# A change to a kernel

A Trainium2 kernel in Tile for eight cores. Each change is traced through the code before it is run; then its result is given, and at the end why.

## The inputs

From the reference program:

~~~python
D_MODEL = 1024
BATCH = 1
SEQ = 1024
DEPTH = 1
HEAD_DIM = 64
ROT_DIM = HEAD_DIM // 4
ROPE_THETA = 500000.0
NSA_HEADS = 8
NSA_KV_GROUPS = 2
NSA_HPG = NSA_HEADS // NSA_KV_GROUPS
CMP_BLOCK = 32
CMP_STRIDE = 16
CMP_HIDDEN = 256
SLC_BLOCK = 64
SLC_TOPK = 16
WINDOW = 512
NSA_QBLOCK = 64
FORCED_SCORE = 1e4
HGRN_HEADS = 4
HGRN_DK = 64
HGRN_DV = 64
HGRN_CHUNK = 64
MEM_HEADS = 4
MEM_TOKENS = 256
NSA_WIDTH = NSA_HEADS * HEAD_DIM
NSA_KV_WIDTH = NSA_KV_GROUPS * HEAD_DIM
HGRN_WIDTH = HGRN_HEADS * HGRN_DK
MEM_WIDTH = MEM_HEADS * HEAD_DIM
MIX_WIDTH = NSA_WIDTH + HGRN_WIDTH + MEM_WIDTH
IN_SIZES = (NSA_WIDTH, NSA_KV_WIDTH, NSA_KV_WIDTH, NSA_KV_WIDTH, NSA_KV_WIDTH, NSA_KV_WIDTH, NSA_KV_WIDTH,
            3 * NSA_HEADS, HGRN_WIDTH, HGRN_WIDTH, HGRN_WIDTH, HGRN_WIDTH, MEM_WIDTH)
IN_WIDTH = sum(IN_SIZES)
D_FF = 2816
EPS = 1e-6
MASK_VALUE = -1e30
kernel_name = "hybrid_nsa_hgrn2_memory_macaron"
~~~

The reference program's inputs, by name, type and shape, before any split over the cores:

~~~text
x: bfloat16 [1, 1024, 1024]
mem: bfloat16 [1, 256, 1024]
ffn1_norm: bfloat16 [1, 1024]
ffn1_w_gate: bfloat16 [1, 1024, 2816]
ffn1_w_up: bfloat16 [1, 1024, 2816]
ffn1_w_down: bfloat16 [1, 2816, 1024]
mix_norm: bfloat16 [1, 1024]
w_in: bfloat16 [1, 1024, 2584]
w_out: bfloat16 [1, 1024, 1024]
nsa_q_norm: bfloat16 [1, 64]
nsa_k_norm: bfloat16 [1, 64]
cmp_pos_k: bfloat16 [1, 32, 64]
cmp_w1_k: bfloat16 [1, 2048, 256]
cmp_w2_k: bfloat16 [1, 256, 64]
cmp_pos_v: bfloat16 [1, 32, 64]
cmp_w1_v: bfloat16 [1, 2048, 256]
cmp_w2_v: bfloat16 [1, 256, 64]
nsa_out_norm: bfloat16 [1, 512]
hgrn_lb_logits: bfloat16 [2, 256]
hgrn_out_norm: bfloat16 [1, 256]
mem_norm: bfloat16 [1, 1024]
mem_w_k: bfloat16 [1, 1024, 256]
mem_w_v: bfloat16 [1, 1024, 256]
mem_q_norm: bfloat16 [1, 64]
mem_k_norm: bfloat16 [1, 64]
mem_out_norm: bfloat16 [1, 256]
ffn2_norm: bfloat16 [1, 1024]
ffn2_w_gate: bfloat16 [1, 1024, 2816]
ffn2_w_up: bfloat16 [1, 1024, 2816]
ffn2_w_down: bfloat16 [1, 2816, 1024]
~~~

## The kernel

This version passes the check below. Parts that the changes do not touch are left out, as marked.

~~~python
from contextlib import ExitStack
import numpy as np
import ml_dtypes
import concourse.bass as bass
from concourse import mybir
F32 = mybir.dt.float32
F16 = mybir.dt.float16
BF16 = mybir.dt.bfloat16
U16 = mybir.dt.uint16
ACT = mybir.ActivationFunctionType
ALU = mybir.AluOpType
AX = mybir.AxisListType
# ... lines 13 to 20 left out
C_T, C_S, PW2 = 0, 128, 388
# ... lines 22 to 28 left out
def _consts():
# ... lines 30 to 34 left out
    id16 = np.eye(128, dtype=np.float16)
# ... lines 36 to 66 left out
    fix = np.concatenate([_u16(id16), _u16(masks), hm, _u16(d16)], axis=1)
# ... lines 68 to 74 left out
def _body(tc, nc, ins, outs, es):
# ... lines 76 to 82 left out
    V, S, G, T = nc.vector, nc.scalar, nc.gpsimd, nc.tensor
# ... lines 84 to 94 left out
    id16 = fix[:, 0:128].bitcast(F16)
# ... lines 96 to 139 left out
    zwm = cp.tile([128, 512], F16, name="zer")
    zer = zwm[:, 0:260]
# ... lines 142 to 146 left out
    def rstd_of(dst, ss, n):
        S.activation(dst, ss, ACT.Ln, bias=epsb[:dst.shape[0], 0:1], scale=1.0 / n)
        S.activation(dst, dst, ACT.Exp, scale=-0.5)
# ... lines 150 to 152 left out
    def sumsq_v(dst, src, n):
        junk = a2.tile([128, D], BF16, name="junkv", tag="sq", bufs=1)
        V.tensor_tensor_reduce(out=junk[:, :n], in0=src, in1=src, scale=1.0, scalar=0.0, op0=ALU.mult, op1=ALU.add, accum_out=dst)
# ... lines 156 to 158 left out
    def x_stat(hf):
# ... lines 160 to 163 left out
        for t in range(4):
            V.tensor_scalar(dgx[:, 4 * hf + t, :], id16, ssx[hf][:, t:t + 1], None, ALU.mult)
    def x_T(hf):
        sl = slice(4 * hf, 4 * hf + 4)
        for k in range(8):
# ... lines 169 to 173 left out
            else:
                S.activation(hTa[:, k, sl, :], pt[:], ACT.Copy, scale=gains[:, k:k + 1])
    FT = [(0, 128), (128, 128), (256, 96)]
    aT1 = ep.tile([128, 3, 8, 128], F16, name="aT1")
    def up_mm(hf, fi):
        sl = slice(4 * hf, 4 * hf + 4)
# ... lines 180 to 185 left out
    def up_act(hf, fi, pg, pu):
        sl = slice(4 * hf, 4 * hf + 4)
# ... lines 188 to 229 left out
    w1, w2, pos = {}, {}, {}
    for a in "kv":
        w1[a] = chunk()[:].rearrange("p a b -> p (a b)").rearrange("p (k f) -> p k f", f=256)
        nc.sync.dma_start(out=w1[a], in_=ins["cmp_w1_" + a][0].rearrange("(k p) f -> p k f", p=128))
# ... lines 234 to 239 left out
    for t in (ksa, kwa):
        G.memset(t[64:128].rearrange("p a b c -> p (a b c)"), 0.0)
        G.memset(t[64:68].rearrange("p a b c -> p (a b c)"), 1.0)
# ... lines 243 to 249 left out
    for t in (qA, qS, qW):
        G.memset(t[64:128].rearrange("p a b -> p (a b)"), 0.0)
        G.memset(t[96:97].rearrange("p a b -> p (a b)"), BIG)
    vm = op.tile([128, 2, 4, 65], F16, name="vm")
    G.memset(vm[:, :, :, 64:65], 1.0)
    def scaled_T(src, r, mul, gcol, dst, ks, evac=("V", "A")):
        dg = a2.tile([128, 128], F16, name="dg")
        V.tensor_scalar(dg[:], id16, r, mul, ALU.mult, ALU.mult)
        plain_T(src, dg[:], gcol, dst, ks, evac)
    def plain_T(src, dg, gcol, dst, ks, evac=("V", "A")):
        ks = list(ks)
        for i in range(0, len(ks), 4):
# ... lines 262 to 266 left out
            if evac[(i // 4) % len(evac)] == "V":
                V.tensor_tensor(dst[:, kk[0]:kk[0] + n, :], pt[:, :n, :], gains[:, gcol + kk[0]:gcol + kk[0] + n].unsqueeze(2).to_broadcast([128, n, 128]), ALU.mult)
            else:
                for j, k in enumerate(kk):
                    S.activation(dst[:, k, :], pt[:, j, :], ACT.Copy, scale=gains[:, gcol + k:gcol + k + 1])
# ... lines 272 to 276 left out
    def rope_to(dst, src, nh):
        t = a2.tile([128, 2, 8, 16], F32, name="ropet")
        bc = lambda a: a.unsqueeze(1).to_broadcast([128, nh, a.shape[1]])
# ... lines 280 to 282 left out
        V.tensor_tensor(dst[:, :, 0:16], t[:, 0, :nh, :], t[:, 1, :nh, :], ALU.add)
# ... lines 284 to 291 left out
    def head_fin(sq):
        n = sq.shape[1]
        ss = a2.tile([128, 8], F32, name="hss", bufs=4)
        V.tensor_reduce(ss[:, :n], sq, AX.X, ALU.add)
        rstd_of(ss[:, :n], ss[:, :n], 64)
        return ss[:, :n]
    def hg(j, n):
        return hgain[:, j:j + 1, :].to_broadcast([128, n, 64])
    def bch(r, n):
        return r.unsqueeze(2).to_broadcast([128, n, 64])
    def sigmoid(dst, src):
        S.activation(dst, src, ACT.Relu, bias=c80[:, 0:1])
        S.activation(dst, dst, ACT.Exp, bias=c80[:, 0:1], scale=-1.0)
        S.activation(dst, dst, ACT.Ln, bias=one1[:, 0:1])
        S.activation(dst, dst, ACT.Exp, scale=-1.0)
    def sig_steps(pairs):
        for i in range(4):
            for dst, src in pairs:
                if i == 0:
                    S.activation(dst, src, ACT.Relu, bias=c80[:, 0:1])
                elif i == 1:
                    S.activation(dst, dst, ACT.Exp, bias=c80[:, 0:1], scale=-1.0)
                elif i == 2:
                    S.activation(dst, dst, ACT.Ln, bias=one1[:, 0:1])
                else:
                    S.activation(dst, dst, ACT.Exp, scale=-1.0)
# ... lines 318 to 333 left out
    def down(c0, w):
        pt = piece(part, c0, w)
        m = 512 // w
        for t in range(0, 8, m):
            po = bank([128, m, w])
            for j in range(m):
                for fi, (f0, fw) in enumerate(FT):
                    T.matmul(po[:, j, :], aT1[:fw, fi, t + j, :], wd[:fw, fi, c0:c0 + w], start=fi == 0, stop=fi == 2)
            evac(pt[:, t:t + m, :], po[:])
# ... lines 343 to 347 left out
    def x1_piece(i, c0, w):
        acc = bank([128, 512])
        rc = piece(rcv, c0, w)
        for r in range(8):
            T.matmul(acc[:, :w], id16, rc[:, r, :], start=r == 0, stop=r == 7)
        cs = slice(c0, c0 + w)
        V.scalar_tensor_tensor(x1[:, cs], acc[:, :w], 0.5 / ASC, xo[:, cs], ALU.mult, ALU.add)
        sumsq(ss1[:, i:i + 1], x1[:, cs], w)
        V.tensor_scalar(x1s[:, cs], x1[:, cs], ASC, None, ALU.mult)
    kmT = op.tile([64, 4, 256], F16, name="kmT")
    ssm = op.tile([128, 2], F32, name="ssm")
    for t in range(2):
        sumsq(ssm[:, t:t + 1], memx[:, t, :], D)
    rstd_of(ssm[:], ssm[:], D)
    down(*PIECES[0])
    for t in range(2):
        scaled_T(memx[:, t, :], ssm[:, t:t + 1], 1.0, 24, memh[:, :, t * 128:(t + 1) * 128], range(8))
    down(*PIECES[1])
    down(*PIECES[2])
    def mem_mm(t):
        pk = bank([128, 2, 4, 64])
        for c, wt in enumerate((w_mk, w_mv)):
            for k in range(8):
                T.matmul(pk[:, c].rearrange("p a b -> p (a b)"), memh[:, k, t * 128:(t + 1) * 128], wt[:, k, :], start=k == 0, stop=k == 7)
        return pk
    def mem_post(t, pk):
        sq = head_sq([pk[:, 0]])
        S.copy(vm[:, t, :, 0:64], pk[:, 1])
        kmf = a2.tile([128, 4, 64], F32, name="kmf")
        V.tensor_tensor(kmf[:], pk[:, 0], hg(3, 4), ALU.mult)
        rm = head_fin(sq)
        kmn = a2.tile([128, 4, 64], F16, name="kmn")
        V.tensor_tensor(kmn[:], kmf[:], bch(rm, 4), ALU.mult)
        return kmn
    def mem_T(t, kmn):
        ptm = bank([64, 4, 128], F16)
        for h in range(4):
            T.transpose(ptm[:, h, :], kmn[:, h, :], id16)
        S.copy(kmT[:, :, t * 128:(t + 1) * 128], ptm[:])
    lbt = op.tile([128, 4], F32, name="lbt")
    V.tensor_tensor(lbt[:, 0:2], gains[:, 40:42], gains[:, 42:44], ALU.subtract)
    sigmoid(lbt[:, 0:2], lbt[:, 0:2])
    V.tensor_scalar(lbt[:, 2:4], lbt[:, 0:2], -1.0, 1.0, ALU.mult, ALU.add)
# ... lines 391 to 397 stand in the diff
    x1_piece(0, *PIECES[0])
    pk1 = mem_mm(1)
    x1_piece(1, *PIECES[1])
    x1_piece(2, *PIECES[2])
    es1.close()
    es2 = ExitStack()
    ap = es2.enter_context(tc.sbuf_pool(name="act", bufs=1, reuse_waits="tile"))
    def sum_rstd(ss, n, d):
        r = a2.tile([128, 1], F32, name="r1")
        V.tensor_reduce(r[:], ss[:, 0:n], AX.X, ALU.add)
        rstd_of(r[:], r[:], d)
        return r
    hT = ap.tile([128, 8, 128], F16, name="hT", tag="hT")
    r1 = sum_rstd(ss1, 3, D)
    mem_T(0, kmn0)
    warm(6)
    scaled_T(x1s, r1[:, 0:1], 1.0 / ASC, 8, hT, range(8))
    LAT, LATP = 0.14, 0.2
    ENG = {"V": V, "S": S, "G": G}
    steps, tl = [], {}
    s2bufs = 7
    CAP = {"bank": 8, "s2": s2bufs, "P": 6}
    def newtile(key, pool):
        if pool == "bank":
            tl[key] = bank([128, 512])
        elif pool == "P":
            tl[key] = a2.tile([128, 4, 128], F16, name="P", tag="P", bufs=CAP["P"])
        else:
            tl[key] = ap.tile([128, 512], F32, name="s2", tag="s2", bufs=s2bufs)
    def op_(eng, dur, fn, r="", w="", al="", lat=0.0, pri=0.0):
        durs = dict(zip(eng, dur)) if isinstance(dur, tuple) else {eng: dur}
        al = [tuple(a.split(":")) if ":" in a else (a, "bank") for a in al.split()]
        steps.append(dict(durs=durs, fn=fn, r=r.split(), w=w.split(), al=al, lat=lat, pri=pri))
    def run_steps(pre):
        n = len(steps)
        deps = [dict() for _ in range(n)]
# ... lines 434 to 468 left out
        for i in range(n - 1, -1, -1):
            rank[i] = mind[i] + steps[i]["lat"] + max([0.0] + [rank[j] + LAT for j in succ[i]])
# ... lines 471 to 479 left out
        while left_n:
# ... lines 481 to 516 left out
            done[i], eng_of[i] = st + d + steps[i]["lat"], e
# ... lines 518 to 527 left out
        for st, i, e, gap in order:
# ... lines 529 to 531 left out
            if e == "T" and gap > 0.6 and s["al"] and s["al"][0][1] == "bank":
                warm(min(8, int((gap - 0.1) / 0.27)), tl[s["al"][0][0]])
            s["fn"](ENG.get(e))
        return max(t for t in done)
    def cpy(e, dst, src):
        if e is S:
            S.copy(dst, src)
        else:
            e.tensor_copy(dst, src)
    def vw(key, h=None, parts=slice(0, 128), n=512, dt=F32):
        t = tl[key][parts]
        if len(t.shape) == 3:
            t = t.rearrange("p a b -> p (a b)")
        if dt != F32:
            t = t.bitcast(dt)
        t = t[:, :n]
        return t if h is None else t.rearrange("p (h d) -> p h d", h=h)
    def small(name, w):
        return ap.tile([128, w], F32, name=name)
    def step_proj(key, wt, w, dur):
        def f(e):
            for k in range(8):
                T.matmul(tl[key][:, :w], hT[:, k, :], wt[:, k, :w], start=k == 0, stop=k == 7)
# ... lines 555 to 562 left out
    G.memset(vpay[:, :, 64:65], 1.0)
    G.memset(ev1r[:, 0:4, :], 0)
# ... lines 565 to 567 left out
    rk = small("rk", 4)
# ... lines 569 to 571 left out
    kv3 = lambda: vw("kv", 8)
    kw3 = lambda: vw("kw", 4, n=256)
    step_proj("kv", w_kv, 512, 2.15)
    op_("S", .2, lambda e: S.activation(vw("sqk", 8)[:, 0:2, :], kv3()[:, 4:6, :], ACT.Square), r="kv", w="sqk", al="sqk:s2")
    op_("V", .2, lambda e: V.tensor_tensor(kn[:, :, 0, :], kv3()[:, 4:6, :], hg(1, 2), ALU.mult), r="kv", w="kn0")
    step_proj("kw", w_kw, 280, 1.2)
    op_("S", .2, lambda e: S.activation(vw("sqk", 8)[:, 2:4, :], kw3()[:, 0:2, :], ACT.Square), r="kw sqk", w="sqk1")
    op_("V", .2, lambda e: V.tensor_tensor(kn[:, :, 1, :], kw3()[:, 0:2, :], hg(1, 2), ALU.mult), r="kw", w="kn1")
    op_("V", .34, lambda e: V.tensor_reduce(rk[:], vw("sqk", 8)[:, 0:4, :], AX.X, ALU.add), r="sqk sqk1", w="rk")
# ... lines 581 to 583 left out
    op_("V", .34, lambda e: V.tensor_tensor(kr[:], kn[:], rk[:].rearrange("p (b g) -> p g b", b=2).unsqueeze(3).to_broadcast([128, 2, 2, 64]), ALU.mult), r="kn rk kn0 kn1", w="kr")
    def f_ptk(e):
        for g in range(2):
            T.transpose(vw("ptk", 2, n=256, dt=F16)[:, g, :], kr[:, g].rearrange("p b d -> p (b d)"), id16)
    op_("T", .14, f_ptk, r="kr", w="ptk", al="ptk")
    op_("V", .2, lambda e: V.tensor_copy(kpay, vw("ptk", 2, n=256, dt=F16)), r="ptk", w="kpay")
    op_("SV", (.16, .2), lambda e: cpy(e, vpay[:, 0:2, 0:64], kv3()[:, 6:8, :]), r="kv", w="vp0")
    op_("SV", (.16, .2), lambda e: cpy(e, vpay[:, 2:4, 0:64], kw3()[:, 2:4, :]), r="kw", w="vp1")
    def f_ag1(e):
        with tc.collective(replica_groups=GROUPS, shared_outs=[ev1r[:, 4:12, :]], sems=1) as cc:
            (recv,) = cc.sems
            inc = cc.remote_dma_broadcast_einops(ev1r[:, 4:12, :], pay1r[:], remote_sem=recv, repeat="R p f -> S p R f")
            cc.wait_inc(recv, inc, acquire=[ev1r[:, 4:12, :]])
    op_("G", .2, f_ag1, r="kpay vp0 vp1", w="ev1", lat=3.7)
    op_("V", .14, lambda e: V.tensor_copy(ksa[0:64, :, 0, :], kpay[0:64]), r="kpay", w="ksao")
    op_("V", .14, lambda e: V.tensor_copy(kwa[0:64, :, 0, :], kpay[64:128]), r="kpay", w="kwao")
    qn_ = lambda: vw("qn", 8)
    rq = small("rq", 8)
    qr = ap.tile([128, 8, 64], F16, name="qr")
    qa3 = lambda: vw("qa", 8)
    step_proj("qa", w_qa, 512, 2.15)
    op_("S", .48, lambda e: S.activation(vw("sqq"), vw("qa"), ACT.Square), r="qa", w="sqq", al="sqq:s2")
    op_("V", .6, lambda e: V.tensor_tensor(qn_(), qa3(), hg(0, 8), ALU.mult), r="qa", w="qn", al="qn:s2")
    op_("V", .6, lambda e: V.tensor_reduce(rq[:], vw("sqq", 8), AX.X, ALU.add), r="sqq", w="rq")
    step_rstd(rq[:], "rq", 64)
    op_("V", .75, lambda e: rope_to(qn_(), qn_(), 8), r="qn", w="qn")
    op_("V", .6, lambda e: V.tensor_tensor(qr[:], qn_(), bch(rq[:], 8), ALU.mult), r="qn rq", w="qr")
    def f_ptq(e):
        for h in range(8):
            T.transpose(vw("ptq", 8, slice(0, 64), 1024, F16)[:, h, :], qr[:, h, :], id16)
    op_("T", .55, f_ptq, r="qr", w="ptq", al="ptq")
    for g in range(2):
        hs = slice(4 * g, 4 * g + 4)
        op_("SV", (.48, .34), lambda e, hs=hs: cpy(e, qA[0:64, hs, :], vw("ptq", 8, slice(0, 64), 1024, F16)[:, hs, :]), r="ptq", w="qA%d" % g)
    for g in range(2):
        hs = slice(4 * g, 4 * g + 4)
        op_("GV", (.55, .2), lambda e, hs=hs: cpy(e, qS[0:64, hs], qA[0:64, hs]), r="qA%d" % g, w="qS%d" % g)
# ... lines 621 to 627 stand in the diff
    def f_ptc(e):
# ... lines 629 to 654 stand in the diff
    qh = ap.tile([128, 2, 128], F32, name="qh")
    E = ap.tile([128, 7, 256], F32, name="E", tag="E")
    Z = ap.tile([128, 7, 256], BF16, name="Z", tag="Z")
    vh = ap.tile([128, 4, 64], F16, name="vh")
    gh = ap.tile([128, 256], F32, name="gh")
    keT = ap.tile([128, 2, 128], BF16, name="keT")
    q2 = qh[:].rearrange("p a t -> p (a t)")
    k2 = kh[:].rearrange("p a t -> p (a t)")
    b = E[:, 5, :]
    def f_qf(e):
        for j in range(4):
            for k in range(8):
                T.matmul(vw("qf", 4)[:, j, :], w_qf[:, k, j * 128:(j + 1) * 128], hT[:, k, :], start=k == 0, stop=k == 7)
    op_("T", 2.15, f_qf, w="qf", al="qf")
    op_("S", .57, lambda e: S.activation(vw("sgf"), vw("qf"), ACT.Relu, bias=c80[:, 0:1]), r="qf", w="sgf", al="sgf:s2")
    op_("S", .52, lambda e: S.activation(vw("sgf"), vw("sgf"), ACT.Exp, bias=c80[:, 0:1], scale=-1.0), r="sgf", w="sgf")
    op_("S", .61, lambda e: S.activation(vw("sgf"), vw("sgf"), ACT.Ln, bias=one1[:, 0:1]), r="sgf", w="sgf")
    op_("S", .52, lambda e: S.activation(vw("sgf"), vw("sgf"), ACT.Exp, scale=-1.0), r="sgf", w="sgf")
    def f_fg(e):
        for p in range(2):
            V.tensor_scalar(fg[:, p, :], vw("sgf", 4)[:, 2 + p, :], lbt[:, 2 + p:3 + p], lbt[:, p:p + 1], ALU.mult, ALU.add)
    op_("V", .26, f_fg, r="sgf", w="fg")
    op_("S", .31, lambda e: S.activation(lf[:], fg[:], ACT.Ln), r="fg", w="lf")
    op_("V", .2, lambda e: V.tensor_scalar(kh[:], fg[:], -1.0, 1.0, ALU.mult, ALU.add), r="fg", w="kh")
    def f_scan(e):
        for p in range(2):
            V.tensor_tensor_scan(E[:, 5, p * 128:(p + 1) * 128], ones[:], lf[:, p, :], 0.0, ALU.mult, ALU.add)
    op_("V", .64, f_scan, r="lf", w="E5")
    bvw = lambda L: b.rearrange("p (n l) -> p n l", l=L)
    op_("V", .34, lambda e: V.tensor_tensor(E[:, 6, :].rearrange("p (n l) -> p n l", l=128), bvw(128)[:, :, 127:128].to_broadcast([128, 2, 128]), bvw(128), ALU.subtract), r="E5", w="E6")
    Ex = lambda: vw("Ex", 2)
    op_("S", .52, lambda e: S.activation(Ex(), E[:, 5:7, :], ACT.Exp), r="E5 E6", w="Ex", al="Ex:s2")
    op_("VG", (.34, .68), lambda e: e.tensor_tensor(Z[:, 6, :], Ex()[:, 1, :], k2, ALU.mult), r="Ex kh", w="Z6")
    def f_pke(e):
        for p in range(2):
            T.transpose(vw("pke", 2, n=256, dt=BF16)[:, p, :], Z[:, 6, p * 128:(p + 1) * 128], idb)
    op_("T", .14, f_pke, r="Z6", w="pke", al="pke")
    op_("SV", (.26, .2), lambda e: cpy(e, keT[:], vw("pke", 2, n=256, dt=BF16)), r="pke", w="keT")
    step_proj("ig", w_ig, 512, 2.15)
    op_("SV", (.26, .34), lambda e: cpy(e, vh[:], vw("ig", n=256).rearrange("p (h d) -> p h d", d=64)), r="ig", w="vh")
    op_("SV", (.26, .34), lambda e: cpy(e, gh[:], vw("ig")[:, 256:512]), r="ig", w="gh")
    def f_pst(e):
        pst = vw("pst", 2, n=128)
        for hd in range(4):
            p, hh = hd // 2, hd % 2
            T.matmul(pst[hh * 64:hh * 64 + 64, p, :], keT[:, p, hh * 64:hh * 64 + 64], vh[:, hd, :], start=True, stop=True)
    op_("T", .14, f_pst, r="keT vh", w="pst", al="pst")
    stp = pay2[:, C_S:C_S + 260].bitcast(F32)
    op_("SV", (.08, .08), lambda e: cpy(e, stp[:, 128:130], Ex()[:, 0, :].rearrange("p (a t) -> p a t", a=2)[:, :, 127]), r="Ex", w="p2e")
    op_("SV", (.16, .2), lambda e: cpy(e, stp[:, 0:128], vw("pst", n=128)), r="pst", w="p2s")
    ev2r = ap.tile([128, 8, PW2], U16, name="every2")
    ev2 = ev2r[:].bitcast(F16)
    def f_ag2(e):
        with tc.collective(replica_groups=GROUPS, shared_outs=[ev2r[:]], sems=1) as cc:
# ... lines 709 to 715 stand in the diff
        f0 = 0
        for n in (4, 4, 4, 4, 4, 2):
            w = n * 128
            for nm in ("gate", "up"):
                yield ("u", n, ins["ffn2_w_" + nm][0][:, f0:f0 + w].rearrange("(k p) f -> p k f", p=128), w, 8)
            f0 += w
        for c in range(2):
            for f in (0, 8, 16):
                n = min(8, 22 - f)
                yield ("d", n, ins["ffn2_w_down"][0][f * 128:(f + n) * 128, c * 512:(c + 1) * 512].rearrange("(k p) d -> p k d", p=128), 512, n)
    pieces2 = list(ffn2_pieces())
    def load2(n, pool, tag):
        while n and len(tiles2) < len(pieces2):
            kind, m, src, w, k = pieces2[len(tiles2)]
            t = pool.tile([128, 8, 512], BF16, name=tag, tag=tag)
            nc.sync.dma_start(out=t[:, :k, :w], in_=src)
            tiles2.append(t)
            n -= 1
    def f_late(e):
        nc.sync.dma_start(out=gate[:], in_=ev2r[0:1, 7, 0:8])
        for c in range(2):
            t = chunk()
            nc.sync.dma_start(out=t[:], in_=ins["w_out"][0][:, c * 512:(c + 1) * 512].rearrange("(k p) f -> p k f", p=128))
            w_o.append(t)
        load2(7, wp, "wchunk")
    op_("S", .07, lambda e: S.copy(gf, vw("kw", n=280)[:, 256:280]), r="kw", w="gf0")
    def step_sig(dst, src, al, dur, k0, k1):
        op_("S", dur, lambda e: S.activation(dst(), src(), ACT.Relu, bias=c80[:, 0:1]), r=k0, w=k1, al=al)
        op_("S", dur, lambda e: S.activation(dst(), dst(), ACT.Exp, bias=c80[:, 0:1], scale=-1.0), r=k1, w=k1)
        op_("S", dur, lambda e: S.activation(dst(), dst(), ACT.Ln, bias=one1[:, 0:1]), r=k1, w=k1)
        op_("S", dur, lambda e: S.activation(dst(), dst(), ACT.Exp, scale=-1.0), r=k1, w=k1)
    step_sig(lambda: gf, lambda: gf, "", .21, "gf0", "gf")
    step_sig(lambda: vw("sgg", n=256), lambda: gh[:], "sgg:s2", .4, "gh", "sgg")
    op_("GV", (.68, .34), lambda e: e.tensor_tensor(gh[:], gh[:], vw("sgg", n=256), ALU.mult), r="gh sgg", w="gh")
    kmn1 = ap.tile([128, 4, 64], F16, name="kmn1")
    kmf = ap.tile([128, 4, 64], F32, name="kmf1")
    rkm, rqm = small("rkm", 4), small("rqm", 4)
# ... lines 753 to 762 left out
    tl["pk1"] = pk1
    pkf = lambda c: pk1[:, c]
    op_("S", .26, lambda e: S.activation(vw("sqkm", 8)[:, 0:4, :], pkf(0), ACT.Square), r="pk1", w="sqkm", al="sqkm:s2")
    op_("SV", (.26, .34), lambda e: cpy(e, vm[:, 1, :, 0:64], pkf(1)), r="pk1", w="vm1")
    op_("V", .34, lambda e: V.tensor_tensor(kmf[:], pkf(0), hg(3, 4), ALU.mult), r="pk1", w="kmf")
    op_("V", .34, lambda e: V.tensor_reduce(rkm[:], vw("sqkm", 8)[:, 0:4, :], AX.X, ALU.add), r="sqkm", w="rkm")
    step_rstd(rkm[:], "rkm", 64)
    op_("VG", (.34, .68), lambda e: e.tensor_tensor(kmn1[:], kmf[:], bch(rkm[:], 4), ALU.mult), r="kmf rkm", w="kmn1")
    def f_T4(key, src, i):
        def f(e):
            for h in range(4):
                T.transpose(vw(key, 4, slice(0, 64), 512, F16)[:, h, :], src[:, h, :], id16)
        return f
    op_("T", .27, f_T4("ptkm", kmn1, id16), r="kmn1", w="ptkm", al="ptkm")
    op_("SV", (.48, .34), lambda e: cpy(e, kmT[:, :, 128:256], vw("ptkm", 4, slice(0, 64), 512, F16)), r="ptkm", w="kmT1")
    step_proj("qm", w_qm, 256, 1.1)
    op_("S", .26, lambda e: S.activation(vw("sqm", n=256), vw("qm", n=256), ACT.Square), r="qm", w="sqm", al="sqm:s2")
    op_("V", .34, lambda e: V.tensor_tensor(qmf[:], vw("qm", 4, n=256), hg(2, 4), ALU.mult), r="qm", w="qmf")
    op_("V", .34, lambda e: V.tensor_reduce(rqm[:], vw("sqm", 4, n=256), AX.X, ALU.add), r="sqm", w="rqm")
    step_rstd(rqm[:], "rqm", 64)
    op_("VG", (.34, .68), lambda e: e.tensor_tensor(qmn[:], qmf[:], bch(rqm[:], 4), ALU.mult), r="qmf rqm", w="qmn")
    op_("T", .27, f_T4("ptqm", qmn, id16), r="qmn", w="ptqm", al="ptqm")
    op_("SV", (.48, .34), lambda e: cpy(e, qmT[:], vw("ptqm", 4, slice(0, 64), 512, F16)), r="ptqm", w="qmT")
    for hp in range(2):
        k = "psm%d" % hp
        def f_s(e, k=k, hp=hp):
            for j in range(2):
                T.matmul(vw(k, 2)[:, j, :], qmT[:, hp * 2 + j, :], kmT[:, hp * 2 + j, :], start=True, stop=True)
        op_("T", .27, f_s, r="qmT kmT1", w=k, al=k)
        op_("V", .6, lambda e, k=k, hp=hp: V.tensor_reduce(nmm[:, hp * 2:hp * 2 + 2], vw(k, 2), AX.X, ALU.max, negate=True), r=k, w="nmm%d" % hp)
        for j in range(2):
            op_("S", .36, lambda e, k=k, h=hp * 2 + j, j=j: S.activation(pm()[:, h, :], vw(k, 2)[:, j, :], ACT.Exp, bias=nmm[:, h:h + 1]), r=k + " nmm%d" % hp + (" pm" if hp + j else ""), w="pm" if hp + j == 0 else "pm%d" % (2 * hp + j), al="" if hp + j else "pm:s2")
    def f_ptp(e):
        for j in range(8):
            T.transpose(vw("ptp", 8, n=1024, dt=F16)[:, j, :], pm()[:, j // 2, (j % 2) * 128:(j % 2) * 128 + 128], id16)
    op_("T", .55, f_ptp, r="pm pm1 pm2 pm3", w="ptp", al="ptp")
    op_("SV", (.9, .62), lambda e: cpy(e, pmT(), vw("ptp", 8, n=1024, dt=F16)), r="ptp", w="pmT", al="pmT:s2")
# ... lines 800 to 804 left out
    rlm = small("rlm", 4)
# ... lines 806 to 814 left out
    op_("V", .17, lambda e: V.tensor_scalar(dgm[:], id16, ssy[:, 1:2], None, ALU.mult), r="ssym", w="dgm")
    def step_mT(key, ks, dg, r, w):
# ... lines 817 to 821 left out
        op_("V", .17 * n, lambda e: V.tensor_tensor(mT[:, k0:k0 + n, :], vw(key, 4)[:, :n, :], gains[:, 32 + k0:32 + k0 + n].unsqueeze(2).to_broadcast([128, n, 128]), ALU.mult), r=key, w=w)
# ... lines 823 to 830 left out
    def bc4(m):
        return m.unsqueeze(1).to_broadcast([128, 4, 128])
    for g in range(2):
        op_("VG", (.55, .9), lambda e, g=g: cpy(e, ksa[0:64, g, 1:8, :], evk[0:64, g, 0:7]), r="ev1", w="ksa%d" % g)
        def f_gw(e, g=g):
            cpy(e, kwa[0:64, g, 1:4, :], wk[:, g, 1:4, :])
            cpy(e, kwa[0:64, g, 4, :], wk[:, g, 0, :])
        op_("G", .7, f_gw, r="ev1", w="kwa%d" % g)
        if g == 0:
            op_("G", .57, lambda e: cpy(e, vwin[:].rearrange("p r g d -> p r (g d)"), wsl[:, :, C_V + 130:C_V + 260]), r="ev1", w="vwin")
    def vsl(g, j):
        return vpay[:, g, :] if j == 0 else every1[:, 3 + j, C_V + g * 65:C_V + g * 65 + 65]
    def vwn(g, j):
        return vpay[:, 2 + g, :] if j == 0 else vwin[:, j if j < 4 else 0, g, :]
    def step_masked(key, mask, g, kt, j0, dst, r, w):
        def f(e):
            ps = vw(key, 4)
            T.matmul(ps, idb, bc4(mask), start=True, stop=True)
            for j in range(4):
                T.matmul(ps[:, j, :], qA[:, g * 4 + j, :], kt[:, g, j0, :], start=False, stop=True, skip_group_check=True)
        op_("T", .55, f, r=r, w=key, al=key)
        op_("V", .6, lambda e: V.tensor_reduce(dst, vw(key, 4), AX.X, ALU.max), r=key, w=w)
    def step_fin(g, br):
        qt, mx = ((qS, mxs), (qW, mxw))[br]
        nm = small("nm%d%d" % (g, br), 4)
        nmz = ap.tile([128, 4, 4], F16, name="nmz%d%d" % (g, br))
        ks = ["mx%d%d%s" % (g, br, x) for x in (["o"] + ["%d%d" % (j, c) for j in range(4) for c in range(2)] if br == 0 else ["o"] + ["%d" % j for j in range(4)])]
        def f(e):
            V.tensor_reduce(nm[:], mx[:, g * 4:g * 4 + 4, :], AX.X, ALU.max, negate=True)
            V.tensor_tensor(nmz[:], nm[:].unsqueeze(2).to_broadcast([128, 4, 4]), d16, ALU.mult)
        op_("V", .31, f, r=" ".join(ks), w="nmz%d%d" % (g, br))
        key = "pn%d%d" % (g, br)
        def f2(e):
            for h in range(4):
                T.matmul(vw(key, 4)[64:68, h, :], nmz[:, h, :], id16, start=True, stop=True)
        op_("T", .3, f2, r="nmz%d%d" % (g, br), w=key, al=key)
        op_("SV", (.48, .6), lambda e: cpy(e, qt[64:68, g * 4:g * 4 + 4, :], vw(key, 4)[64:68]), r=key + " q%s%d" % ("SW"[br], g), w="q%s%dn" % ("SW"[br], g))
    for g in range(2):
        step_masked("mo%d" % g, m_own, g, ksa, 0, mxs[:, g * 4:g * 4 + 4, 0], "qA%d ksao" % g, "mx%d0o" % g)
        for j in range(4):
            for c in range(2):
                h, n, key = g * 4 + j, (512, 384)[c], "ms%d%d%d" % (g, j, c)
                op_("T", (.27, .2)[c], lambda e, g=g, h=h, c=c, n=n, key=key: T.matmul(tl[key][:, :n], qA[:, h, :], ksa[:, g, 1 + 4 * c:1 + 4 * c + n // 128, :], start=True, stop=True),
                    r="qA%d ksa%d" % (g, g), w=key, al=key)
                op_("V", (.6, .47)[c], lambda e, h=h, c=c, n=n, key=key: V.tensor_reduce(mxs[:, h, 1 + c:2 + c], tl[key][:, :n], AX.X, ALU.max), r=key, w="mx%d0%d%d" % (g, j, c))
        step_fin(g, 0)
        step_masked("mf%d" % g, m_far, g, kwa, 4, mxw[:, g * 4:g * 4 + 4, 0], "qA%d kwa%d" % (g, g), "mx%d1o" % g)
        for j in range(4):
            h, key = g * 4 + j, "mw%d%d" % (g, j)
            def f_w(e, g=g, h=h, key=key):
                ps = vw(key, 4)
                T.matmul(ps, qA[:, h, :], kwa[:, g, 0:4, :], start=True, stop=True)
                T.matmul(ps[:, 0, :], idb, m_own, start=False, stop=True, skip_group_check=True)
            op_("T", .34, f_w, r="qA%d kwa%d kwao" % (g, g), w=key, al=key)
            op_("V", .6, lambda e, h=h, key=key: V.tensor_reduce(mxw[:, h, 1:2], tl[key][:], AX.X, ALU.max), r=key, w="mx%d1%d" % (g, j))
        step_fin(g, 1)
    oo = [[ap.tile([128, 4, 64], F32, name="oo%d%d" % (g, k)) for k in range(3)] for g in range(2)]
    for g in range(2):
        for br in range(2):
            qt, kt = ((qS, ksa), (qW, kwa))[br]
            nt, po = (8, 5)[br], "po%d%d" % (g, br)
            qk, kk = "q%s%d q%s%dn" % ("SW"[br], g, "SW"[br], g), ("ksa%d ksao" % g, "kwa%d kwao vwin" % g)[br]
            for j in range(nt):
                u = "%d%d%d" % (g, br, j)
                mask = m_ownT if j == 0 else (m_farT if (br == 1 and j == 4) else None)
                def f_sc(e, g=g, j=j, u=u, mask=mask, kt=kt, qt=qt):
                    ps = vw("sc" + u, 4)
                    if mask is not None:
                        T.matmul(ps, idb, bc4(mask), start=True, stop=False)
                    T.matmul(ps, kt[:, g, j, :], qt[:, g * 4:g * 4 + 4, :], start=mask is None, stop=True)
                op_("T", .27 if mask is None else .54, f_sc, r=qk + " " + kk, w="sc%s unit" % u, al="sc%s P%s:P" % (u, u))
# ... lines 902 to 912 stand in the diff
                V.reciprocal(ls[:], o[:, :, 64])
                fc = facs[:, 1 + br, g * 4:g * 4 + 4]
                V.tensor_tensor(fc, ls[:], gates[:, g * 4:g * 4 + 4, 1 + br], ALU.mult)
                V.tensor_tensor(oo[g][1 + br][:], o[:, :, 0:64], fc.unsqueeze(2).to_broadcast([128, 4, 64]), ALU.mult)
            op_("V", .75, f_fin, r=po + " gf", w="oo%d%d" % (g, 1 + br))
    AT = ap.tile([128, 4, 128], BF16, name="AT")
    ATv = AT[:].rearrange("s (p h) t -> s p h t", h=2)
    op_("V", .34, lambda e: V.scalar_tensor_tensor(qh[:], vw("sgf", 4)[:, 0:2, :], 0.125, vw("qf", 4)[:, 0:2, :], ALU.mult, ALU.mult), r="sgf qf", w="qh")
    for li, L in enumerate([64, 32, 16]):
        op_("GV", (.57, .34), lambda e, li=li, L=L: e.tensor_tensor(E[:, li, :].rearrange("p (n l) -> p n l", l=2 * L), bvw(2 * L),
# ... lines 923 to 930 stand in the diff
            hv = lambda a, half=half, L=L: a.rearrange("p (n h l) -> p n h l", h=2, l=L)[:, :, half, :]
            op_("GV", (.41, .2), lambda e, li=li, src=src, hv=hv: e.tensor_tensor(hv(Z[:, li, :]), hv(E[:, li, :]), hv(src), ALU.mult), r="EA " + sk, w="Z%d%d" % (li, half))
    op_("GV", (.68, .34), lambda e: e.tensor_tensor(Z[:, 3, :], E[:, 3, :], q2, ALU.mult), r="EB qh", w="Z3")
    op_("GV", (.68, .34), lambda e: e.tensor_tensor(Z[:, 4, :], E[:, 4, :], k2, ALU.mult), r="EB kh", w="Z4")
    op_("GV", (.68, .34), lambda e: e.tensor_tensor(Z[:, 5, :], Ex()[:, 0, :], q2, ALU.mult), r="Ex qh", w="Z5")
    for hh in range(2):
        r_ = slice(hh * 64, hh * 64 + 64)
        def f_pA(e, hh=hh, r_=r_):
            pA = vw("pA%d" % hh, 2, n=256)
            T.matmul(tl["pA%d" % hh][:, 0:256], id16, zer[:, 0:256], start=True, stop=True)
            for p in range(2):
                for li, L in enumerate([64, 32, 16]):
                    for n in range(64 // L):
                        s0 = 2 * L * n
                        c = p * 128 + s0
                        T.matmul(pA[s0:s0 + L, p, s0 + L:s0 + 2 * L], Z[r_, li, c:c + L], Z[r_, li, c + L:c + 2 * L],
                                 start=False, stop=True, skip_group_check=True)
        op_("T", .8, f_pA, r="Z00 Z01 Z10 Z11 Z20 Z21", w="pA%d" % hh, al="pA%d" % hh)
        def f_pD(e, hh=hh, r_=r_):
            for p in range(2):
                c = slice(p * 128, p * 128 + 128)
                T.matmul(vw("pD%d" % hh, 2, n=256)[:, p, :], Z[r_, 4, c], Z[r_, 3, c], start=True, stop=True)
        op_("T", .14, f_pD, r="Z3 Z4", w="pD%d" % hh, al="pD%d" % hh)
        op_("SV", (.26, .34), lambda e, hh=hh: cpy(e, ATv[:, :, hh, :], vw("pA%d" % hh, 2, n=256)), r="pA%d" % hh, w="AT%d" % hh)
        op_("V", .34, lambda e, hh=hh: V.copy_predicated(ATv[:, :, hh, :], hmk[:, 3:4, :].to_broadcast([128, 2, 128]), vw("pD%d" % hh, 2, n=256)), r="pD%d" % hh, w="AT%d" % hh)
    sev = ev2[:, :, C_S:C_S + 260].bitcast(F32)
    wsuf = ap.tile([128, 8, 2], F32, name="wsuf")
    decm = ap.tile([128, 8, 2], F32, name="decm")
    stb = ap.tile([128, 2, 64], BF16, name="stb")
    smk = ap.tile([128, 7, 128], BF16, name="smk")
    def f_st(e):
        e.tensor_tensor(decm[:], sev[:, :, 128:130], svt[:, 0:8].unsqueeze(2).to_broadcast([128, 8, 2]), ALU.mult)
        e.tensor_tensor(decm[:], decm[:], svt[:, 8:16].unsqueeze(2).to_broadcast([128, 8, 2]), ALU.add)
        e.memset(wsuf[:, 6, :], 1.0)
        for r in range(5, -1, -1):
            e.tensor_tensor(wsuf[:, r, :], wsuf[:, r + 1, :], decm[:, r + 1, :], ALU.mult)
        e.tensor_tensor(wsuf[:, 0:7, :], wsuf[:, 0:7, :], svt[:, 0:7].unsqueeze(2).to_broadcast([128, 7, 2]), ALU.mult)
    op_("G", 2.3, f_st, r="ev2", w="wsuf")
    for p in range(2):
        op_("GV", (.9, .5), lambda e, p=p: e.tensor_tensor(smk[:, :, p * 64:p * 64 + 64], sev[:, 0:7, p * 64:p * 64 + 64], wsuf[:, 0:7, p:p + 1].to_broadcast([128, 7, 64]), ALU.mult), r="wsuf ev2", w="smk%d" % p)
    def f_st2(e):
        for r in range(7):
            T.matmul(tl["st"][:, 0:128], idb, smk[:, r, :], start=r == 0, stop=r == 6)
    op_("T", .5, f_st2, r="smk0 smk1", w="st", al="st")
    op_("SV", (.16, .2), lambda e: cpy(e, stb[:].rearrange("p a b -> p (a b)"), tl["st"][:, 0:128]), r="st", w="stb")
# ... lines 976 to 979 left out
    for hh in range(2):
        def f_poi(e, hh=hh):
            r_ = slice(hh * 64, hh * 64 + 64)
# ... lines 983 to 987 left out
    roh = small("roh", 4)
    for hh in range(2):
        op_("SV", (.16, .2), lambda e, hh=hh: cpy(e, ohi[:].rearrange("t (p h) v -> t p h v", h=2)[:, :, hh, :], vw("poi%d" % hh, 2, n=128)), r="poi%d" % hh, w="ohi%d" % hh)
    op_("V", .34, lambda e: V.tensor_tensor(oh[:], vw("poh", 4, n=256), ohi[:], ALU.add), r="poh ohi0 ohi1", w="oh")
    op_("S", .26, lambda e: S.activation(vw("sqo", 8)[:, 0:4, :], oh[:], ACT.Square), r="oh", w="sqo", al="sqo:s2")
    op_("V", .34, lambda e: V.tensor_reduce(roh[:], vw("sqo", 8)[:, 0:4, :], AX.X, ALU.add), r="sqo", w="roh")
# ... lines 994 to 996 left out
    step_mT("pmx45", (4, 5), id16, "mixg", "mT45")
    hid16 = ap.tile([128, 2, 4, 64], F16, name="hid16")
    hid = lambda: vw("hid").rearrange("p (h j n) -> p h j n", h=2, j=4)
    def f_hid(e, ht):
        eT = ev2[:, :, C_T:C_T + 128].rearrange("p r (h b j n) -> p r h b j n", h=2, b=2, j=4)
        hv = hid()[:, ht].rearrange("p j (r n) -> p j r n", n=8)
        ea = eT[:, :, ht, 0].rearrange("p r j n -> p j r n")
        eb = eT[:, :, ht, 1].rearrange("p r j n -> p j r n")
        e.tensor_tensor(hv[:, :, :, 0:7], ea[:, :, :, 0:7], eb[:, :, :, 1:8], ALU.add)
        e.tensor_tensor(hv[:, :, 0:7, 7], ea[:, :, 0:7, 7], eb[:, :, 1:8, 0], ALU.add)
        e.tensor_copy(hv[:, :, 7, 7], ea[:, :, 7, 7])
    op_("GV", (1.0, .6), lambda e: f_hid(e, 0), r="ev2", w="hid0", al="hid:s2")
    op_("GV", (1.0, .6), lambda e: f_hid(e, 1), r="ev2 hid0", w="hid")
    op_("GV", (.7, .34), lambda e: e.tensor_scalar(vw("hidc"), vw("hid"), -80.0, None, ALU.max), r="hid hid0", w="hidc", al="hidc:s2")
    op_("S", .52, lambda e: S.activation(vw("hidc"), vw("hidc"), ACT.Exp, scale=-1.0), r="hidc", w="hidc")
    op_("S", .61, lambda e: S.activation(vw("hidc"), vw("hidc"), ACT.Ln, bias=one1[:, 0:1]), r="hidc", w="hidc")
    op_("S", .52, lambda e: S.activation(vw("hidc"), vw("hidc"), ACT.Exp, scale=-1.0), r="hidc", w="hidc")
    op_("V", .6, lambda e: V.tensor_tensor(hid16[:].rearrange("p h j n -> p (h j n)"), vw("hid"), vw("hidc"), ALU.mult), r="hid hid0 hidc", w="hid16")
    vc = ap.tile([64, 2, 65], F16, name="vc")
    G.memset(vc[:, :, 64:65], 1.0)
# ... lines 1017 to 1021 left out
    h64 = slice(0, 64)
    def f_pc(e):
        for j in range(4):
            for ht in range(2):
                T.matmul(vw("pc", 4, h64, 256)[:, j, :], hid16[:, ht, j, :], w2["kv"[j // 2]][:, ht, :], start=ht == 0, stop=ht == 1)
    op_("T", .28, f_pc, r="hid16", w="pc", al="pc")
    op_("S", .16, lambda e: S.activation(sqc[:], vw("pc", 4, h64, 256)[:, 0:2, :], ACT.Square), r="pc", w="sqc")
    op_("SV", (.16, .2), lambda e: cpy(e, vc[:, :, 0:64], vw("pc", 4, h64, 256)[:, 2:4, :]), r="pc", w="vc")
    op_("V", .2, lambda e: V.tensor_reduce(ssc[:], sqc[:], AX.X, ALU.add), r="sqc", w="ssc")
    op_("V", .2, lambda e: V.tensor_tensor(kcf[:], vw("pc", 4, h64, 256)[:, 0:2, :], hgain[0:64, 1:2, :].to_broadcast([64, 2, 64]), ALU.mult), r="pc", w="kcf")
    step_rstd(ssc[:], "ssc", 64)
    op_("V", .2, lambda e: V.tensor_tensor(kcn[:], kcf[:], ssc[:].unsqueeze(2).to_broadcast([64, 2, 64]), ALU.mult), r="kcf ssc", w="kcn")
    def f_kcT(e):
        for g in range(2):
            T.transpose(vw("ptkc", 2, h64, 128, F16)[:, g, :], kcn[:, g, :], id16[0:64, 0:64])
    op_("T", .14, f_kcT, r="kcn", w="ptkc", al="ptkc")
    op_("SV", (.16, .16), lambda e: cpy(e, kcT[:], vw("ptkc", 2, h64, 128, F16)), r="ptkc", w="kcT")
    def f_psc(e):
        psc = vw("psc", 8)
        T.matmul(psc, idb, cmk.unsqueeze(1).to_broadcast([128, 8, 64]), start=True, stop=True)
        for h in range(8):
            T.matmul(psc[:, h, :], qA[0:64, h, :], kcT[:, h // 4, :], start=False, stop=True, skip_group_check=True)
    op_("T", .6, f_psc, r="qA0 qA1 kcT", w="psc", al="psc")
    mc = small("mc", 8)
    nmzc = ap.tile([128, 8, 4], F16, name="nmzc")
    nrow = lambda: vw("nrow", 8, slice(0, 4), 1024, F16)
    def f_mc(e):
        V.tensor_reduce(mc[:], vw("psc", 8), AX.X, ALU.max, negate=True)
        for g in range(2):
            V.scalar_tensor_tensor(nmzc[:, 4 * g:4 * g + 4, :], mc[:, 4 * g:4 * g + 4].unsqueeze(2).to_broadcast([128, 4, 4]), BIG, d16, ALU.min, ALU.mult)
    op_("V", .92, f_mc, r="psc", w="nmzc")
    for g in range(2):
        key = "pnc%d" % g
        def f_pn(e, g=g, key=key):
            for h in range(4):
                T.matmul(vw(key, 4, slice(0, 4))[:, h, :], nmzc[:, 4 * g + h, :], id16, start=True, stop=True)
        op_("T", .3, f_pn, r="nmzc", w=key, al=key)
        op_("SV", (.48, .6), lambda e, g=g, key=key: cpy(e, nrow()[:, 4 * g:4 * g + 4, :], vw(key, 4, slice(0, 4))), r=key + (" nrow" if g else ""), w="nrow1" if g else "nrow", al="" if g else "nrow:s2")
        def f_cp(e, g=g):
            ps = vw("cs%d" % g, 4, h64)
            T.matmul(ps, idb[0:64, 0:64], cmkT.unsqueeze(1).to_broadcast([64, 4, 128]), start=True, stop=False)
            T.matmul(ps, kcT[:, g, :], qA[0:64, 4 * g:4 * g + 4, :], start=False, stop=False)
            T.matmul(ps, on4[:], nrow()[:, 4 * g:4 * g + 4, :], start=False, stop=True)
        op_("T", .8, f_cp, r="kcT qA%d nrow%s" % (g, " nrow1" if g else ""), w="cs%d" % g, al="cs%d cP%d:P" % (g, g))
        op_("S", .48, lambda e, g=g: S.activation(tl["cP%d" % g][0:64], vw("cs%d" % g, 4, h64), ACT.Exp), r="cs%d" % g, w="cP%d" % g)
        def f_co(e, g=g):
            for h in range(4):
                T.matmul(vw("co%d" % g, 4, n=260)[:, h, :], tl["cP%d" % g][0:64, h, :], vc[:, g, :], start=True, stop=True)
        op_("T", .14, f_co, r="cP%d vc" % g, w="co%d" % g, al="co%d" % g)
        def f_cf(e, g=g):
# ... lines 1072 to 1077 left out
            V.tensor_tensor(oo[g][0][:], o[:, :, 0:64], fc.unsqueeze(2).to_broadcast([128, 4, 64]), ALU.mult)
        op_("V", 1.0, f_cf, r="co%d gf" % g, w="oo%d0" % g)
    x2, x2s, ss2 = x1, x1s, ss1
    rn = small("rn", 1)
    for g in range(2):
        op_("GV", (.68, .34), lambda e, g=g: e.tensor_tensor(oo[g][0][:], oo[g][0][:], oo[g][1][:], ALU.add), r="oo%d0 oo%d1" % (g, g), w="oo%d0" % g)
        op_("VG", (.34, .68), lambda e, g=g: e.tensor_tensor(mixh[:, g * 256:g * 256 + 256].rearrange("p (h d) -> p h d", d=64), oo[g][0][:], oo[g][2][:], ALU.add), r="oo%d0 oo%d2" % (g, g), w="mix%d" % g)
        op_("S", .4, lambda e, g=g: sumsq(ssn[:, g:g + 1], mixh[:, g * 256:g * 256 + 256], 256), r="mix%d" % g, w="ssn%d" % g)
        step_mT("pmx%d" % g, (2 * g, 2 * g + 1), id16, "mix%d" % g, "mT%d" % g)
    op_("V", .08, lambda e: V.tensor_reduce(rn[:], ssn[:], AX.X, ALU.add), r="ssn0 ssn1", w="rn")
    step_rstd(rn[:], "rn", 512)
    op_("Q", .01, f_late, r="ev2", w="late")
    def f_mm(e, key, ks, c, first, last):
        for i, k in enumerate(ks):
            T.matmul(tl[key][:], mT[:, k, :], w_o[c][:, k, :], start=first and i == 0, stop=last and i == len(ks) - 1)
    for c in range(2):
        cs = slice(c * 512, c * 512 + 512)
        op_("T", 1.08, lambda e, c=c: f_mm(e, "pr%d" % c, (6, 7, 4, 5), c, True, True), r="mT67 mT45 late", w="pr%d" % c, al="pr%d" % c)
        op_("V", .6, lambda e, c=c, cs=cs: V.tensor_tensor(x2[:, cs], tl["pr%d" % c][:], x1[:, cs], ALU.add), r="pr%d" % c, w="x2%d" % c)
# ... lines 1097 to 1099 left out
    for c in range(2):
        cs = slice(c * 512, c * 512 + 512)
        op_("V", .6, lambda e, c=c, cs=cs: V.scalar_tensor_tensor(x2[:, cs], tl["pq%d" % c][:], rn[:, 0:1], x2[:, cs], ALU.mult, ALU.add), r="pq%d rn x2%d" % (c, c), w="x2%d" % c)
        op_("S", .6, lambda e, c=c, cs=cs: sumsq(ss2[:, c:c + 1], x2[:, cs], 512), r="x2%d" % c, w="ss2%d" % c)
        op_("V", .34, lambda e, cs=cs: V.tensor_scalar(x2s[:, cs], x2[:, cs], ASC, None, ALU.mult), r="x2%d" % c, w="x2s%d" % c)
# ... lines 1105 to 1126 left out
    for pi, (c0, w) in enumerate([(0, 256), (256, 256), (512, 256), (768, 128), (896, 128)]):
        po = bank([128, 512])
        for f in range(22):
            T.matmul(po[:, :w], aT2[:, f, :], tiles2[12 + 3 * (c0 // 512) + f // 8][:, f % 8, c0 % 512:c0 % 512 + w], start=f == 0, stop=f == 21)
        yb = op.tile([128, w], BF16, name="yb%d" % pi)
        V.scalar_tensor_tensor(yb[:], po[:, :w], 0.5 / ASC, x2[:, c0:c0 + w], ALU.mult, ALU.add)
# ... lines 1133 to 1140 left out
~~~

## The check

Each version is built for the chip and then run in the instruction-level simulator with its race detector on. The run must end, and the outputs must be finite and agree with the reference within bounds. A version can fail by a data race, a semaphore race, a deadlock, NaN or inf, wrong values, a read of memory that it has not written, or a refusal by the build. The simulator fills memory that was never written with NaN and refuses most reads of bytes that still belong to an earlier tile. Tile gives a tile its slot at its first write; tiles of one tag take their slots in the order in which the code first writes them, while other ready work may be reordered; a deadlock over slots is found when the kernel is built.

## Change 1, to the kernel above

~~~diff
--- before.py
+++ after.py
@@ -391,7 +391,7 @@
     ppos = bank([128, 2, 16])
     for ai, a in enumerate("kv"):
         T.matmul(ppos[:, ai, :], pos[a][:], idb[:16, :16], start=True, stop=True)
-    posT = op.tile([128, 2, 16], F32, name="posT")
+    posT = op.tile([128, 2, 16], BF16, name="posT")
     S.copy(posT[:], ppos[:])
     pk0 = mem_mm(0)
     kmn0 = mem_post(0, pk0)
@@ -621,7 +621,7 @@
         op_("GV", (.55, .2), lambda e, hs=hs: cpy(e, qW[0:64, hs], qA[0:64, hs]), r="qA%d" % g, w="qW%d" % g)
     pay2r = ap.tile([128, PW2], U16, name="pay2")
     pay2 = pay2r[:].bitcast(F16)
-    kcab = ap.tile([128, 2, 4, 64], F16, name="kcab")
+    kca = ap.tile([128, 4, 64], F16, name="kca")
     op_("V", .5, lambda e: rope_to(krc[:, 0:2, :], kv3()[:, 0:2, :], 2), r="kv", w="krc0")
     op_("SV", (.13, .2), lambda e: cpy(e, krc[:, 0:2, 16:64], kv3()[:, 0:2, 16:64]), r="kv", w="krc1")
     op_("SV", (.16, .2), lambda e: cpy(e, krc[:, 2:4, :], kv3()[:, 2:4, :]), r="kv", w="krc2")
@@ -629,26 +629,30 @@
         for j in range(4):
             T.transpose(vw("ptc", 4, slice(0, 64), 512, F16)[:, j, :], krc[:, j, :], id16)
     op_("T", .27, f_ptc, r="krc0 krc1 krc2", w="ptc", al="ptc")
-    def f_kcab(e, ab, ai, h):
-        pev = vw("ptc", 4, slice(0, 64), 512, F16).rearrange("p j (n l two) -> p j n l two", l=8, two=2)
-        r = slice(64 * h, 64 * h + 64)
-        V.tensor_tensor(kcab[r, ab, 2 * ai:2 * ai + 2, :].rearrange("p j (n l) -> p j n l", l=8),
-                        pev[:, 2 * ai:2 * ai + 2, :, :, h],
-                        posT[r, ai, ab * 8:ab * 8 + 8].unsqueeze(1).unsqueeze(1).to_broadcast([64, 2, 8, 8]), ALU.add)
-    for ai in range(2):
-        for ab in range(2):
-            for h in range(2):
-                op_("V", .2, lambda e, a=(ab, ai, h): f_kcab(e, *a), r="ptc", w="kcab%d%d%d" % (ai, ab, h))
+    for h in range(2):
+        op_("SV", (.26, .2), lambda e, h=h: cpy(e, kca[64 * h:64 * h + 64].rearrange("p j c -> p (j c)"), vw("ptc", None, slice(0, 64), 512, F16).rearrange("p (c two) -> p c two", two=2)[:, :, h]), r="ptc", w="kca%d" % h)
+    def f_hp(e):
+        for ht in range(2):
+            for ai in range(2):
+                for k in range(16):
+                    T.matmul(tl["hp"][:, 2 * ht + ai:2 * ht + ai + 1], w1["kv"[ai]][:, k, ht * 128:(ht + 1) * 128], posT[:, ai, k:k + 1], start=k == 0, stop=k == 15)
+    op_("T", 1.6, f_hp, w="hp", al="hp")
+    hps = small("hps", 4)
+    op_("SV", (.07, .07), lambda e: cpy(e, hps[:], tl["hp"][:, 0:4]), r="hp", w="hps")
     def f_psT(e, ai):
         o = vw("psT", n=128).rearrange("p (h b j n) -> p h b j n", h=2, b=2, j=4)
         for ht in range(2):
             for ab in range(2):
                 for lp in range(8):
                     T.matmul(o[:, ht, ab, 2 * ai:2 * ai + 2, :], w1["kv"[ai]][:, ab * 8 + lp, ht * 128:(ht + 1) * 128],
-                             kcab[:, ab, 2 * ai:2 * ai + 2, lp::8], start=lp == 0, stop=lp == 7)
-    op_("T", .9, lambda e: f_psT(e, 0), r="kcab000 kcab001 kcab010 kcab011", w="psT", al="psT")
-    op_("T", .9, lambda e: f_psT(e, 1), r="psT kcab100 kcab101 kcab110 kcab111", w="psT1")
-    op_("SV", (.16, .2), lambda e: cpy(e, pay2[:, C_T:C_T + 128], vw("psT", n=128)), r="psT psT1", w="p2t")
+                             kca[:, 2 * ai:2 * ai + 2, lp::8], start=lp == 0, stop=lp == 7)
+    op_("T", .9, lambda e: f_psT(e, 0), r="kca0 kca1", w="psT", al="psT")
+    op_("T", .9, lambda e: f_psT(e, 1), r="psT kca0 kca1", w="psT1")
+    p2v = pay2[:, C_T:C_T + 128].rearrange("p (h b c) -> p h b c", h=2, b=2)
+    psv = lambda: vw("psT", n=128).rearrange("p (h b c) -> p h b c", h=2, b=2)
+    op_("V", .2, lambda e: V.tensor_tensor(p2v[:, :, 0, :].rearrange("p h (a c) -> p h a c", a=2), psv()[:, :, 0, :].rearrange("p h (a c) -> p h a c", a=2),
+                                           hps[:].rearrange("p (h a) -> p h a", h=2).unsqueeze(3).to_broadcast([128, 2, 2, 16]), ALU.add), r="psT psT1 hps", w="p2t")
+    op_("SV", (.13, .15), lambda e: cpy(e, p2v[:, :, 1, :], psv()[:, :, 1, :]), r="psT psT1", w="p2u")
     fg = ap.tile([128, 2, 128], F32, name="fg")
     lf = ap.tile([128, 2, 128], F32, name="lf")
     kh = ap.tile([128, 2, 128], F32, name="kh")
@@ -709,7 +713,7 @@
             (recv,) = cc.sems
             inc = cc.remote_dma_broadcast_einops(ev2r[:], pay2r[:], remote_sem=recv, repeat="R p f -> S p R f")
             cc.wait_inc(recv, inc, acquire=[ev2r[:]])
-    op_("G", .2, f_ag2, r="p2t p2e p2s ev1", w="ev2", lat=3.6)
+    op_("G", .2, f_ag2, r="p2t p2u p2e p2s ev1", w="ev2", lat=3.6)
     gate = cp.tile([1, 8], U16, name="gate")
     w_o, tiles2 = [], []
     def ffn2_pieces():
@@ -902,11 +906,9 @@
                 op_("S", .48, lambda e, u=u: S.activation(tl["P" + u][:], vw("sc" + u, 4), ACT.Exp), r="sc" + u, w="P" + u)
                 def f_pv(e, g=g, br=br, j=j, u=u, po=po, nt=nt):
                     o = vw(po, 4, n=260)
-                    if j == 0:
-                        T.matmul(tl[po][:, 0:260], id16, zer, start=True, stop=True, skip_group_check=True)
                     for h in range(4):
-                        T.matmul(o[:, h, :], tl["P" + u][:, h, :], (vsl, vwn)[br](g, j), start=False, stop=j == nt - 1, skip_group_check=True)
-                op_("T", .14 + (.14 if j == 0 else 0), f_pv, r="P" + u + " ev1", w=po, al=po if j == 0 else "")
+                        T.matmul(o[:, h, :], tl["P" + u][:, h, :], (vsl, vwn)[br](g, j), start=j == 0, stop=j == nt - 1, skip_group_check=True)
+                op_("T", .14, f_pv, r="P" + u + " ev1", w=po, al=po if j == 0 else "")
             def f_fin(e, g=g, br=br, po=po):
                 ls = a2.tile([128, 4], F32, name="ls", bufs=4)
                 o = vw(po, 4, n=260)
@@ -923,8 +925,8 @@
                                                           bvw(2 * L)[:, :, L - 1:L].to_broadcast([128, 128 // L, 2 * L]), ALU.subtract), r="E5", w="E%d" % li)
     op_("GV", (.57, .34), lambda e: e.tensor_tensor(E[:, 3, :].rearrange("p (n l) -> p n l", l=16), bvw(16), bvw(16)[:, :, 7:8].to_broadcast([128, 16, 16]), ALU.subtract), r="E5", w="E3")
     op_("VG", (.2, .45), lambda e: e.tensor_scalar(E[:, 4, :], E[:, 3, :], -1.0, None, ALU.mult), r="E3", w="E4")
-    op_("V", .87, lambda e: V.scalar_tensor_tensor(E[:, 0:3, :], E[:, 0:3, :], -1.0, E[:, 0:3, :], ALU.mult, ALU.min), r="E0 E1 E2", w="EA")
-    op_("S", .72, lambda e: S.activation(E[:, 0:3, :], E[:, 0:3, :], ACT.Exp), r="EA", w="EA")
+    op_("S", .72, lambda e: S.activation(E[:, 0:3, :], E[:, 0:3, :], ACT.Abs), r="E0 E1 E2", w="EA")
+    op_("S", .72, lambda e: S.activation(E[:, 0:3, :], E[:, 0:3, :], ACT.Exp, scale=-1.0), r="EA", w="EA")
     op_("S", .5, lambda e: S.activation(E[:, 3:5, :], E[:, 3:5, :], ACT.Exp), r="E3 E4", w="EB")
     for li, L in enumerate([64, 32, 16]):
         for half, src, sk in ((0, k2, "kh"), (1, q2, "qh")):
~~~

### Trace

1. The hunks, in order.
 - posT: F32 becomes BF16, still [128,2,16].
 - kcab [128,2,4,64] becomes kca [128,4,64] F16.
 - Eight f_kcab adds become two copies into kca. f_hp with PSUM key "hp" and tile hps are new. f_psT reads kca. The copy to pay2 splits into p2t and p2u.
 - f_ag2 gains the read key p2u.
 - f_pv drops its zero matmul over columns 0:260; each head's j == 0 matmul now has `start=j == 0`.
 - E[:, 0:3] gets its negative absolute value by Abs and Exp with scale -1.0 instead of a V op.

2. posT. `S.copy(posT[:], ppos[:])` fills all of it, and its printed reader is now f_hp as a 16-bit moving operand `posT[:, ai, k:k + 1]`, shape [128,1]. `ppos[:, ai, :]` is pos transposed, so posT[p, ai, k] is the position value at flat row k*128+p, which matches w1's "(k p) f -> p k f". The tile has its writer before f_hp is emitted, and Tile makes that edge.

3. kca. The h copy writes partitions 64h to 64h+63, columns (j c), 256 of them. Source: ptc as [64,512], split "(c two)", element c*2+h. Flat 512 is j*128+t, so c = j*64+t//2 and t%2 = h. The old code used t = (n*8+l)*2+h, so the within-j index is n*8+l. `kca[:, 2 * ai:2 * ai + 2, lp::8]` picks n = 0..7 at l = lp, shape [128,2,8], equal to the output `o[:, ht, ab, 2*ai:2*ai+2, :]`. Both halves h=0 and h=1 are written before f_psT (r="kca0 kca1"). ScalarE or VectorE reading PSUM and writing SBUF is a legal pair. kca takes 512 B per partition against 1024 B before.

4. f_hp. For (ht, ai) = (0,0): sixteen matmuls, lhsT w1[:, k, 0:128], output column 0, start at k=0, stop at k=15. Middle trip (0,1): column 1, its start clears the bank's bits, but column 0 is finished and keeps its data. Last trip (1,1): column 3. Each group runs to its end before the next opens, so clearing bits harms nothing. hps copies columns 0:4, all four written. f_psT has the same form: group after group, eight lp each, none reopened; ai=1 touches other columns after ai=0 is complete. Closed by `start=k == 0` in nested order.

5. Is the position term still right? The old sum split k 0..7 into the b=0 half and 8..15 into b=1. f_hid forms ea[n] + eb[n+1], so the total is all sixteen k. Now hps holds all sixteen and goes into b=0 only. The same total follows for each of the 63 real blocks. The entry hv[7,7] is `ea` alone, a block past the end, changed but finite; cmk masks it as before or not in lines not printed. Layout: c = 32 = (a 2)(16), hps is 2*ht+ai = (h a); broadcast [128,2,2,16] fits. p2t writes b=0, p2u writes b=1: together columns C_T to C_T+127, as before, and f_ag2 waits on both keys. w1 chunks can be recycled by f_late only, after ev2, which depends on p2t, hps and hp.

6. Abs and Exp. min(-x, x) = -|x|, then exp(-|x|); the new pair gives |x| then exp(-1.0*|x|). Same value. The Trainium skill's ScalarE page names abs among the functions in every set, so a table is available. EA's two steps keep the same key in order. Equal results.

7. f_pv, the remaining hunk. One bank holds po, with heads at columns 0:65, 65:130, 130:195, 195:260, on all 128 partitions, 1040 B of 2048. Old j == 0: a matmul of zeros with start=True over 0:260, setting the bits of all 260 columns, then start=False adds. New j == 0, by hand:
 - h=0, start=True: bank bits cleared, columns 0:65 written, their bits set.
 - h=1, start=True: the PSUM page of the Trainium skill says a first matmul clears the bits of the whole 2 KiB bank over the quadrants written, not just its own columns. Columns 0:65 keep data but lose their bits. 65:130 set.
 - h=2: likewise; h=3: only 195:260 remain set.

8. Then j == 1, start=False: h=0 finds bits clear in 0:65 and overwrites. The j=0 product for head 0 is gone; the same for heads 1 and 2. Head 3 adds. From j=2 on all bits are set and all heads add. Last, j=7 (br 0) or j=4 (br 1): no further loss. Does anything restore the bits or data between? The only other writer of tl[po] was the removed zero matmul; `skip_group_check=True` quiets the group check. Nothing printed closes this: three heads in four lose tile j=0 in numerator and in column 64, the denominator.

9. What does the loss produce? j=0 is the core's own key tile (ksa[:, g, 0], mask m_ownT). The core of the first 128 tokens has no earlier tokens: the tiles 1..7 are ranks 0..6 and for causality must all be masked there, by the BIG row at partition 96 of qS and qW (the matching ksa and kwa rows, and BIG's value, are in unprinted lines). A masked score after subtracting the own-tile maximum gives an exp of zero. So on that core o[:, 0:3, :] ends as 0, column 64 included. f_fin then does `V.reciprocal(ls[:], o[:, :, 64])`: 1/0 is inf. fc is inf times the gate, and `o[:, :, 0:64]` times fc is 0*inf = NaN, into oo, mixh and on to the output.

10. On later cores, where the denominator is nonzero, the values are finite but lack the diagonal tile: wrong by far more than rounding. That is the second form. If masked scores were only small rather than zero on the first core, the outcome there would be wrong values.

11. Weighing: the compression rewrite and the Abs pair close. The f_pv fault does not depend on schedule, as TensorE matmuls complete in program order. Nonfinite values on the first core are expected to arise in f_fin ahead of any comparison with the reference; finite wrong values are the runner-up. Forecast: failure by inf and NaN.

Verdict before the run: it produces NaN or inf (chance of passing: 7 in 100).

### Result

The version produced NaN or inf.

~~~text
concourse.bass_interp.WorkerFailure: Worker process crashed during simulation: 1 (exit code 1), 2 (exit code 1), 3 (exit code 1), 4 (exit code 1), 5 (exit code 1), 6 (exit code 1), 7 (exit code 1), 8 (exit code 1)
Worker 1 raised bass_rust.NonfiniteError: ls_1634 has 384 nonfinite elements, 75%
(The other workers' errors are in this exception's `raised`, and on stderr.)
~~~

## Trying a fix

Steps 7 to 9 found this fault. `ls_1634` is the [128,4] tile `ls`; 384 of its 512 elements, 75%, are three heads of four on 128 rows. A repair must let only head 0's j == 0 matmul clear the bank's bits.

~~~diff
--- before.py
+++ after.py
@@ -908,5 +908,5 @@
                     o = vw(po, 4, n=260)
                     for h in range(4):
-                        T.matmul(o[:, h, :], tl["P" + u][:, h, :], (vsl, vwn)[br](g, j), start=j == 0, stop=j == nt - 1, skip_group_check=True)
+                        T.matmul(o[:, h, :], tl["P" + u][:, h, :], (vsl, vwn)[br](g, j), start=j == 0 and h == 0, stop=j == nt - 1, skip_group_check=True)
                 op_("T", .14, f_pv, r="P" + u + " ev1", w=po, al=po if j == 0 else "")
             def f_fin(e, g=g, br=br, po=po):
~~~

Head 0 clears the bank on all four quadrants; heads 1 to 3 then find clear bits and overwrite, and every later tile adds. The zero matmul stays removed. The four heads write disjoint columns of one bank, so head 0 must stay first in TensorE's queue; within one tile Tile keeps two TensorE instructions on one bank in the order written. A numeric fault in the new position term could also have been hidden, but its arithmetic closes. Chance of passing: 86 in 100.

The patched version passed the check.

The run confirms that the kernel passes with one clearing matmul per `po` bank in `f_pv`; it also bears out the order that the forecast relies on, since a head 0 start after another head's j == 0 write would have cleared that write's bits and lost its product at the next tile. Tile keeps that order between disjoint columns too, since they lie in one bank of one tile (the patched version was not run on a chip). The patch cures the fault and gives up no part of the change. "A repair must let only head 0's j == 0 matmul clear" is too narrow: putting back the zero matmul with `start=False` adds would also do.

## Why change 1 failed

The deciding rule is from the Trainium skill's PSUM page: a matmul with `first_mm` clears the written-bits of the whole 2 KiB bank over the quadrants it writes. Before the change, one zero matmul over 0:260 with `start=True`, followed by `start=False` throughout, protected these lines.

A chip would be harmed too: the page reports the overwritten partial sum as measured on trn2, with no error raised (this kernel on a chip: not run).

The trace in hindsight. The forecast of the trace was right, and steps 7 and 8 decided it.

Step 8 has a false claim: "The only other writer of tl[po] was the removed zero matmul". In `run_steps`, `warm(min(8, ...), tl[s["al"][0][0]])` can also be handed that tile. It comes before the j = 0 function, whose starts clear its bits, so the finding stands; in the patched version head 0's start does so.

Step 9 rested on left-out mask lines for scores that vanish. The message does not name the heads, the group or the branch, so the match with three whole heads is one of size. Step 5's recycling of `w1` also rests on left-out lines. Step 10's later cores are listed in the message as crashed too (workers 2 to 8), but their errors are not printed.

To carry over. When an initialising matmul over a shared PSUM bank is replaced by per-group starts, follow the written-bits through every group until its last add: only the first matmul issued in that bank and quadrant may clear them while the other groups are still open.
